# A change to a kernel

A Trainium2 kernel in raw Bass. Each change is traced through the code before it is run; then its result is given, and at the end why.

## The inputs

From the reference program:

~~~python
D_MODEL = 1024
BATCH = 1
SEQ = 512
DEPTH = 1
N_META = 16
D_CONV_GRP = D_MODEL
CONV_WIDTH = 3
CONV_HEADS = 8
SSD_HEADS = 16
SSD_HEAD_DIM = 64
D_SSD = SSD_HEADS * SSD_HEAD_DIM
SSD_GROUPS = 4
D_STATE = 128
SSD_CONV = 4
CHUNK = 128
D_MIX = D_CONV_GRP + D_SSD
SSD_XBC = D_SSD + 2 * SSD_GROUPS * D_STATE
D_IN_PROJ = 3 * D_CONV_GRP + D_SSD + SSD_XBC + SSD_HEADS
N_EXPERTS = 32
TOP_K = 4
D_FF = D_MODEL
SWIGLU_ALPHA = 1.702
SWIGLU_LIMIT = 7.0
MOE_BLOCK = 128
EPS = 1e-5
kernel_name = "hymba_conv_ssd_moe_layer"
_drawn_inputs = setup_inputs
def setup_inputs(seed: int = 0) -> dict:
    key = jax.random.key(seed)
    ks = jax.random.split(key, 24)
    f32 = jnp.float32
    nrm = lambda k, shp, s: jax.random.normal(k, shp, f32) * s
    dt = jnp.exp(jax.random.uniform(ks[9], (DEPTH, SSD_HEADS), f32)
                 * (jnp.log(0.1) - jnp.log(0.001)) + jnp.log(0.001))
    return {
        "x": nrm(ks[0], (BATCH, SEQ, D_MODEL), 1.0),
        "meta_tokens": nrm(ks[1], (N_META, D_MODEL), 1.0),
        "norm_mix_w": 1.0 + nrm(ks[2], (DEPTH, D_MODEL), 0.02),
        "w_in": nrm(ks[3], (DEPTH, D_MODEL, D_IN_PROJ), D_MODEL ** -0.5),
        "conv_short_w": nrm(ks[4], (DEPTH, CONV_WIDTH, D_CONV_GRP), CONV_WIDTH ** -0.5),
        "conv_norm_w": 1.0 + nrm(ks[5], (DEPTH, D_CONV_GRP), 0.02),
        "ssd_conv_w": nrm(ks[6], (DEPTH, SSD_CONV, SSD_XBC), SSD_CONV ** -0.5),
        "ssd_conv_b": nrm(ks[7], (DEPTH, SSD_XBC), 0.01),
        "ssd_dt_bias": dt + jnp.log(-jnp.expm1(-dt)),
        "ssd_a_log": jnp.log(jax.random.uniform(ks[8], (DEPTH, SSD_HEADS), f32, 1.0, 16.0)),
        "ssd_d": 1.0 + nrm(ks[10], (DEPTH, SSD_HEADS), 0.1),
        "ssd_norm_w": 1.0 + nrm(ks[11], (DEPTH, D_SSD), 0.02),
        "w_out": nrm(ks[12], (DEPTH, D_MIX, D_MODEL), D_MIX ** -0.5),
        "norm_ffn_w": 1.0 + nrm(ks[13], (DEPTH, D_MODEL), 0.02),
        "router_w": nrm(ks[14], (DEPTH, D_MODEL, N_EXPERTS), D_MODEL ** -0.5),
        "router_b": nrm(ks[15], (DEPTH, N_EXPERTS), 0.01),
        "w_gate_up": nrm(ks[16], (DEPTH, N_EXPERTS, D_MODEL, 2 * D_FF), D_MODEL ** -0.5),
        "b_gate_up": nrm(ks[17], (DEPTH, N_EXPERTS, 2 * D_FF), 0.01),
        "w_down": nrm(ks[18], (DEPTH, N_EXPERTS, D_FF, D_MODEL), D_FF ** -0.5),
        "b_down": nrm(ks[19], (DEPTH, N_EXPERTS, D_MODEL), 0.01),
        "norm_final_w": 1.0 + nrm(ks[20], (D_MODEL,), 0.02),
    }
def setup_inputs(seed=0):
    import zlib
    import numpy as np
    out = dict(_drawn_inputs(seed))
    spreads = {}
    factors = {'b_gate_up': 8.0, 'b_down': 8.0, 'norm_final_w': 2.946}
    for name, (base, spread) in spreads.items():
        noise = np.random.default_rng([zlib.crc32(name.encode()), seed]).standard_normal(out[name].shape)
        drawn = base * np.exp(spread * noise) if base else spread * noise
        out[name] = __import__('jax').numpy.asarray(drawn.astype(out[name].dtype))
    for name, factor in factors.items():
        out[name] = (out[name] * factor).astype(out[name].dtype)
    return out
~~~

## The kernel

This version passes the check below. Parts that the changes do not touch are left out, as marked.

~~~python
from contextlib import ExitStack
import numpy as np
import concourse.bass as bass
from concourse import mybir
F32 = mybir.dt.float32
F32R = mybir.dt.float32r
BF16 = mybir.dt.bfloat16
I32 = mybir.dt.int32
U32 = mybir.dt.uint32
ALU = mybir.AluOpType
ACT = mybir.ActivationFunctionType
AX_X = mybir.AxisListType.X
ds = bass.ds
P = 128
D = 1024
KC = D // P
META = 16
SEQ = 512
LEN = META + SEQ
TT = SEQ // P
HEADS, HD = 16, 64
GROUPS = 4
PER_GROUP = HEADS // GROUPS
XBC_TILES = 16
EXPERTS, TOPK = 32, 4
EPS = 1e-5
ALPHA, LIMIT = 1.702, 7.0
BLOCK = 96
BLOCKS_MAX = -(-SEQ // BLOCK)
CAPACITY = BLOCKS_MAX * BLOCK
# ... lines 31 to 39 stand in the diff
PAR = {}
_n = 0
# ... lines 42 to 46 left out
class Steps:
    def __init__(self, eng, sem):
        self.eng, self.sem, self.before, self.n = eng, sem, 0, 0
    def done(self, ins):
        ins.then_inc(self.sem, 1)
        self.n += 1
    def settled(self):
        self.eng.wait_ge(self.sem, self.before + self.n)
    def enter(self, i, per):
        self.start, self.per = self.before + self.n, per
        self.before, self.n = i * per + self.start, 0
# ... lines 58 to 64 stand in the diff
            return ctx.enter_context(nc.semaphore(name))
        def sb(name, shape, dt=F32):
            return ctx.enter_context(nc.sbuf_tensor(name, shape, dt))
        acs_d = nc.dram_tensor("acs_scratch", [TT, HEADS, P], F32).ap()
# ... lines 69 to 78 stand in the diff
        w_hi = sb("w_hi", [P, 2, KC * P], F32R)
        w_lo = sb("w_lo", [P, 2, KC * P], F32R)
# ... lines 81 to 88 stand in the diff
            n = int(np.prod(shape))
            v = region[:, at:at + n]
            if len(shape) == 2:
                v = v.rearrange("p (a b) -> p a b", a=shape[0])
            if len(shape) == 3:
                v = v.rearrange("p (a b c) -> p a b c", a=shape[0], b=shape[1])
            return v
# ... lines 96 to 118 left out
        h2 = view(reg_a, 0, TT, D)
        w_ffn, w_fin = view(reg_k, 0, D), view(reg_k, D, D)
# ... lines 121 to 127 stand in the diff
        logit = view(reg_a, 4864, EXPERTS)
        flag = view(reg_a, 4928, EXPERTS, BLOCKS_MAX - 1)
        cum = view(reg_a, 5120, EXPERTS * (BLOCKS_MAX - 1))
        hit = view(reg_a, 5312, EXPERTS * (BLOCKS_MAX - 1))
        hit2 = view(reg_a, 5504, EXPERTS * (BLOCKS_MAX - 1))
# ... lines 133 to 148 stand in the diff
        wdt = sb("wdt", [P, KC * HEADS])
        dtk = sb("dtk", [P, (TT + 1) * 80])
        dec = sb("dec", [P, HEADS])
        ident = sb("ident", [P, P])
# ... lines 153 to 171 left out
        pos_f = sb("pos_f", [P, TT * TOPK])
        pos_i = sb("pos_i", [P, TT * TOPK], U32)
# ... lines 174 to 182 stand in the diff
        w_in = [sem(f"w_in{s}") for s in range(SLOTS)]
        consts = sem("consts")
# ... lines 185 to 189 left out
        tile_done, free_a, free_b = sem("tile_done"), sem("free_a"), sem("free_b")
# ... lines 191 to 201 left out
        yz_ready, group_done, ys_ready = sem("yz_ready"), sem("group_done"), sem("ys_ready")
# ... lines 203 to 205 left out
        wout_used = sem("wout_used")
        n2T_done, n2T_ready, logit_done, top_ready, gate_e, m_ready = (
# ... lines 208 to 218 stand in the diff
            [sem(f"yk_in{n}") for n in range(3)], sem("o_sum"), sem("o_ms"), sem("o_ready"), sem("out_out"))
        yk_half = [sem("yk_half_first"), sem("yk_half_last")]
# ... lines 221 to 224 left out
        B_TILES, B_USES = 6, 8
        TD_B = XBC_TILES
        TD_C = TD_B + B_USES * TT
# ... lines 228 to 233 left out
        LAST_TILE = [2, 3, 4, 5, 6, 7, 0, 1]
# ... lines 235 to 247 stand in the diff
            return par[:, ds(PAR[name] + at, n)]
        block = ctx.enter_context(nc.Block())
        @block.sync
        def _(sp):
            for n in range(4):
                sp.dma_start(nT[:, 2 * n:2 * n + 2, :], xT_d[:, 2 * n:2 * n + 2, :]).then_inc(xT_in[n], 16)
                if n == 0:
                    sp.dma_start(par[:, :], par_d).then_inc(par_in, 16)
            sp.dma_start(slot(0)[:, 0:KC * 256], win_d[0]).then_inc(w_in[0], 16)
            sp.dma_start(wdt[:, :], wdt_d).then_inc(par_in, 16)
            sp.dma_start(slot(1)[:, 0:KC * 256], win_d[1]).then_inc(w_in[1], 16)
            sp.dma_start(rw[:, :], rw_d).then_inc(router_in, 16)
            sp.dma_start(rb[:, :], rb_d).then_inc(router_in, 16)
            def hold(sem, value):
                sp.wait_ge(sem, value)
                sp.sem_inc(sp_passed, 1)
# ... lines 264 to 287 left out
            for s in range(4):
                if s < 3:
                    sp.wait_ge(wl_ready, WT_B + B_TILES * (TT - 1) + 4 + s)
                sp.dma_start(slot(s)[:, 0:KC * 256], win_d[8 + 3 * TT + s]).then_inc(w_in[s], 16)
            sp.wait_ge(y_done, TT)
            def wout(r, s):
                sp.dma_start(slot(s)[:, 0:2 * D], wout_d[r]).then_inc(w_in[s], 16)
# ... lines 295 to 300 left out
            sp.dma_start(reg_k[:, :], rows_d).then_inc(rows_in, 16)
# ... lines 302 to 307 stand in the diff
            for m in range(TT):
                sp.wait_ge(n2_ready, m + 1)
                sp.dma_start(n2_d[m * P:(m + 1) * P, :], n2b[:, m % 2, :]).then_inc(n2_out[m % 2], 16)
                if m + 2 < TT:
                    sp.dma_start(x_res[:, m % 2, :], xrow_d[(m + 2) * P:(m + 3) * P, :]).then_inc(x_res_in[m % 2], 16)
                if m == 2:
                    for n in range(8):
# ... lines 315 to 317 left out
                        else:
                            q = n % SLOTS
                            sp.dma_start(slot(q), moe_d[0, q]).then_inc(w_in[q], 16)
# ... lines 321 to 323 left out
            sp.dma_start(blocks[0:1, 2 * EXPERTS:2 * LIST],
# ... lines 325 to 353 stand in the diff
                    for hf in range(2):
                        sp.dma_start(yk[:, 2 * hf:2 * hf + 2, :], rows[:, 2 * hf:2 * hf + 2, :]
                                     ).then_inc(yk_in[0] if hf == 0 else yk_half[m // (TT - 1)], 16)
            for m in range(TT):
                sp.wait_ge(o_ready, m + 1)
                sp.dma_start(out_d[m * P:(m + 1) * P, :], o_sb[m]).then_inc(out_out, 16)
            sp.wait_ge(out_out, 16 * TT)
        @block.gpsimd
        def _(pool):
# ... lines 363 to 367 left out
            steps.done(g.memset(ones_bf[:, :], 1.0))
# ... lines 369 to 374 stand in the diff
            g.affine_select(out=mask[:, :], in_=mask[:, :], compare_op=ALU.is_ge, fill=0.0, base=0,
                            pattern=[[1, P]], channel_multiplier=-1).then_inc(consts, 1)
            g.affine_select(out=lt_bf[:, :], in_=ones_bf[:, :], compare_op=ALU.is_gt, fill=0.0, base=0,
                            pattern=[[1, P]], channel_multiplier=-1).then_inc(consts, 1)
# ... lines 379 to 386 left out
            g.iota(v3[:, :, :, 0], pattern=[[P, TT], [0, TOPK]], base=0, channel_multiplier=1).then_inc(consts, 1)
            g.iota(v3[:, :, :, 1], pattern=[[P, TT], [SEQ, TOPK]], base=0, channel_multiplier=1).then_inc(consts, 1)
            b2 = blocks[:, 0:2 * EXPERTS].rearrange("p (e t) -> p e t", t=2)
            g.iota(b2[:, :, 0], pattern=[[CAPACITY, EXPERTS]], base=0, channel_multiplier=0).then_inc(consts, 1)
            g.iota(b2[:, :, 1], pattern=[[1, EXPERTS]], base=0, channel_multiplier=0).then_inc(consts, 1)
            pool.dma_start(table_d.rearrange("(p r) t -> p (r t)", p=P), pad_tile).then_inc(table_filled, 16)
            def hold(*waits):
                for sem, value in waits:
                    pool.wait_ge(sem, value)
                pool.sem_inc(pool_passed, 1)
            pool.wait_ge(xbc_ready, XBC_TILES)
            g.tensor_copy(chunk, xbc[:, :, META:META + P]).then_inc(chunk_ready, 1)
            with pool.Fori(1, TT) as i:
                hold((state_ready, i + 1))
                g.tensor_copy(chunk, xbc[:, :, ds(i * P + META, P)]).then_inc(chunk_ready, 1)
            pool.wait_ge(table_filled, 16)
            pool.wait_ge(consts, 12)
            for m in range(TT):
# ... lines 405 to 408 left out
                for k in range(TOPK):
                    c = m * TOPK + k
                    g.indirect_dma_start(out=table_d, out_offset=bass.IndirectOffsetOnAxis(ap=pos_i[:, c:c + 1], axis=0),
                                         in_=val[:, 2 * c:2 * c + 2], in_offset=None).then_inc(table_out, 16)
            steps.settled()
            pool.wait_ge(table_out, 16 * TT * TOPK)
            for s in n2_out:
                pool.wait_ge(s, 16 * TT // 2)
            def gather():
# ... lines 418 to 442 stand in the diff
            a = nc.scalar
# ... lines 444 to 451 left out
            for c in range(KC):
                act.wait_ge(norm_ready, c + 1)
                a.copy(n_hi[:, c, :], nT[:, c, :]).then_inc(nh_ready, 1)
            def split(n, done, s, t, here=None):
                if here is not None:
                    act.wait_ge(w_in[s], here)
                if done is not None:
                    act.wait_ge(tile_done, done)
# ... lines 460 to 469 left out
            for c in range(TT + 1):
                lo, hi = (0, META) if c == 0 else (META + (c - 1) * P, META + c * P)
                a.activation(t3[0:HEADS, lo:hi], t2[0:HEADS, lo:hi], ACT.Exp, scale=-1.0,
                             bias=t2[0:HEADS, hi - 1:hi]).then_inc(wend_e, 1)
# ... lines 474 to 529 left out
            for k in range(KC):
# ... lines 531 to 545 left out
                if g >= 2:
                    act.wait_ge(ys_ready, 2 * g - 2)
# ... lines 548 to 551 left out
            def root(m):
                act.wait_ge(h2_ready, m + 1)
                a.activation(junk, h2[:, m, :], ACT.Square, accum_out=small[:, m:m + 1]).then_inc(h2_ss, 1)
                act.wait_ge(rs_raw, GROUPS + 1 + m)
                a.activation(small[:, m:m + 1], small[:, m:m + 1], ACT.Sqrt).then_inc(rs_root, 1)
            def route(m):
                act.wait_ge(n2T_done, m + 1)
                act.wait_ge(logit_done, m)
                a.copy(n2T.rearrange("p c t -> p (c t)"),
                       bank[:, 2 * m:2 * m + 2, :].rearrange("p a b -> p (a b)")).then_inc(n2T_ready, 1)
# ... lines 562 to 567 stand in the diff
            root(2)
            route(1)
            route(2)
            root(3)
# ... lines 572 to 612 stand in the diff
                a.activation(junk, o_sb[m], ACT.Square, accum_out=small[:, m:m + 1]).then_inc(h2_ss, 1)
# ... lines 614 to 616 left out
        def _(dve):
# ... lines 618 to 620 left out
            def rooted(base=None):
                roots[0] += 1
                dve.wait_ge(rs_root, roots[0] if base is None else base)
# ... lines 624 to 661 left out
            for c in range(TT + 1):
                lo, hi = (0, META) if c == 0 else (META + (c - 1) * P, META + c * P)
# ... lines 664 to 690 left out
            v.tensor_tensor(xw[0:META, :, :], bank[0:META, 4:6, :].rearrange("p a (h d) -> p (a h) d", d=HD),
                            dtk[0:META, 32:48].unsqueeze(2).to_broadcast([META, HEADS, HD]), ALU.mult).then_inc(meta_x, 1)
            dve.wait_ge(meta_done, 1)
            v.tensor_copy(state.rearrange("p h d -> p (h d)"),
# ... lines 695 to 700 stand in the diff
                    return i * 4 + FREE0 + n
# ... lines 702 to 855 left out
            def place(m):
# ... lines 857 to 861 left out
                steps.settled()
                pm = pos_f[:, m * TOPK:(m + 1) * TOPK]
# ... lines 864 to 869 stand in the diff
            residual(2)
# ... lines 871 to 892 left out
            for n, what in enumerate((blk_base, blk_expert)):
                steps.done(v.tensor_tensor(hit2, hit, what[:, :], ALU.mult))
# ... lines 895 to 901 stand in the diff
                    c = m * TOPK + k
                    if k == 0:
                        ins = v.tensor_scalar(gm[:, m, :], onehot[:, c, :], gates[:, c:c + 1], None, ALU.mult)
                    else:
                        ins = v.scalar_tensor_tensor(gm[:, m, :], onehot[:, c, :], gates[:, c:c + 1], gm[:, m, :],
                                                     ALU.mult, ALU.add)
# ... lines 908 to 947 stand in the diff
                b = 2 * (m % 2)
                v.tensor_tensor(h2[:, m, :], h2[:, m, :], bank[:, b:b + 2, :].rearrange("p a b -> p (a b)"), ALU.add
# ... lines 950 to 977 left out
        def _(pe):
            mm = nc.tensor.matmul
            def wtile(s, c, t):
                return slot(s)[:, (t * KC + c) * P:(t * KC + c + 1) * P]
# ... lines 982 to 1010 left out
            for c in range(TT + 1):
                lo, hi = (0, META) if c == 0 else (META + (c - 1) * P, META + c * P)
# ... lines 1013 to 1028 left out
            with pe.Fori(0, TT) as i:
# ... lines 1030 to 1067 left out
                for t in range(2):
                    pe.wait_ge(sq_ready, i * 2 + (KC + 1 + t))
                    pe.wait_ge(free[t], i * 4 + FREE0 + 3)
                    mm(pair(t, 0, SEQ), ones[:, :], sqb[:, t, 0:SEQ], start=True, stop=True).then_inc(tile_done, 1)
# ... lines 1072 to 1078 left out
            for k in range(KC):
# ... lines 1080 to 1082 left out
                pe.wait_ge(free[k % 2], FREE_C + k // 2)
                for c in range(KC):
# ... lines 1085 to 1090 stand in the diff
            pe.wait_ge(state_ready, TT + 1)
# ... lines 1092 to 1100 left out
            def wout_here(r):
                pe.wait_ge(w_in[WOUT_SLOT[r]], 16 * WOUT_USE[r])
# ... lines 1103 to 1165 left out
            pe.sem_inc(out_done, 1)
# ... lines 1167 to 1169 left out
            def x_transposes(n):
                pe.wait_ge(x_in, n * 16)
# ... lines 1172 to 1174 left out
                ins.then_inc(xtr_done, 1)
            pe.wait_ge(gm_ready, 1)
            for m in range(TT):
# ... lines 1178 to 1205 stand in the diff
                if m >= 2:
                    pe.wait_ge(bias_added, m - 1)
# ... lines 1208 to 1211 left out
def kernel(**inputs):
# ... lines 1213 to 1233 left out
    w_in = a["w_in"][0]
# ... lines 1235 to 1239 left out
    win = np.stack([tiled(np.concatenate([w_in[:, m:m + P], w_in[:, n:n + P]], axis=1)) for m, n in pairs])
    wdt = chunks(w_in[:, 6 * D:6 * D + HEADS]).reshape(P, -1)
# ... lines 1242 to 1258 stand in the diff
    args = [nc.dram_tensor(k, x.shape, mybir.dt.from_np(x.dtype), kind="ExternalInput").ap() for k, x in arrays.items()]
    out = nc.dram_tensor("out_0", (SEQ, D), F32, kind="ExternalOutput").ap()
# ... lines 1261 to 1263 left out
~~~

## The check

Each version is built for the chip and then run in the instruction-level simulator with its race detector on. The run must end, and the outputs must be finite and agree with the reference within bounds. A version can fail by a data race, a semaphore race, a deadlock, NaN or inf, wrong values, a read of memory that it has not written, or a refusal by the build. The simulator fills memory that was never written with NaN and refuses most reads of bytes that still belong to an earlier tile.

## Change 1, to the kernel above

~~~diff
--- before.py
+++ after.py
@@ -31,9 +31,14 @@
 LIST = 2 * EXPERTS
 PAD = 4096
 GU, DN = 8, 4
-PIECE = KC * 256 + 4
-SPLIT_AFTER = [(), (), (), (), (0,), (1, 2), (3,), ()]
+PIECE = KC * 256
 PIECES = GU + DN
+BUFFERS = 3
+POOL_PIECES = (5, 10)
+N_POOL = len(POOL_PIECES)
+N_DVE = PIECES - N_POOL
+FF_HALF = 512
+DUMP = TOPK * SEQ
 SLOTS = 6
 HALF = LEN // 2
 CHALF = (SEQ + 4) // 2
@@ -58,7 +63,7 @@
     def leave(self, times):
         assert self.n == self.per, (self.n, self.per)
         self.before, self.n = self.start + self.per * times, 0
-def build(nc, xT_d, xrow_d, par_d, wdt_d, win_d, wout_d, rows_d, rw_d, rb_d, moe_d, bd_d, out_d):
+def build(nc, xT_d, xrow_d, par_d, wdt_d, win_d, wout_d, rows_d, rw_d, rb_d, moe_d, bgu_d, bd_d, out_d):
     ctx = ExitStack()
     with ctx:
         def sem(name):
@@ -69,10 +74,13 @@
         n2_d = nc.dram_tensor("n2_scratch", [SEQ, D], F32).ap()
         table_d = nc.dram_tensor("slot_table", [EXPERTS * CAPACITY, 2], I32).ap()
         list_d = nc.dram_tensor("block_list", [EXPERTS, 2], I32).ap()
-        yk_d = nc.dram_tensor("expert_rows", [TOPK * SEQ, D], F32).ap()
+        yk_d = nc.dram_tensor("expert_rows", [DUMP + BLOCK, D], F32).ap()
         ring = sb("ring", [P, SLOTS * PIECE])
         reg_a = sb("reg_a", [P, XBC_TILES * LEN])
-        reg_vcs = sb("reg_vcs", [P, (2 + 2 * KC) * SEQ])
+        with nc.sbuf_tensor("reg_vcs", [P, (2 + 2 * KC) * SEQ], F32) as reg_vcs:
+            pass
+        moe_r = sb("moe_r", [P, 3200], F32R)
+        moe_f = sb("moe_f", [P, (2 + 2 * KC) * SEQ - 3200])
         reg_v, reg_cs = reg_vcs[:, 0:2 * SEQ], reg_vcs[:, 2 * SEQ:]
         n_hi = sb("n_hi", [P, KC, LEN], F32R)
         n_lo = sb("n_lo", [P, KC, LEN], F32R)
@@ -81,8 +89,10 @@
         reg_k = sb("reg_k", [P, XBC_TILES * P])
         reg_x = sb("reg_x", [P, 2 * D])
         reg_b = sb("reg_b", [P, 2 * D])
-        reg_t = sb("reg_t", [P, 2 * 532])
-        reg_q = sb("reg_q", [P, 2 * LEN])
+        with nc.sbuf_tensor("reg_tq", [P, 2 * 532 + 2 * LEN], F32) as reg_tq:
+            pass
+        bias_r = sb("bias_r", [P, 2 * 532 + 2 * LEN], F32R)
+        reg_t, reg_q = reg_tq[:, 0:2 * 532], reg_tq[:, 2 * 532:]
         def slot(s):
             return ring[:, s * PIECE:(s + 1) * PIECE]
         def view(region, at, *shape):
@@ -121,7 +131,7 @@
         x_res = view(reg_x, 0, 2, D)
         n2b = view(reg_b, 0, 2, D)
         n2T = view(reg_v, 0, KC, P)
-        junk = view(reg_q, 0, D)
+        junk = view(reg_a, 7360, D)
         onehot = view(reg_a, 4096, TT * TOPK, EXPERTS)
         posb = view(reg_a, 4608, TT, EXPERTS)
         picked = view(reg_a, 4736, TOPK, EXPERTS)
@@ -133,16 +143,15 @@
         gm = view(reg_a, 5696, TT, EXPERTS)
         b_down = view(reg_a, 5824, D)
         gT = view(reg_a, 6848, TT, P)
-        xg = view(reg_cs, 0, D)
-        xT = view(reg_cs, 1024, KC, BLOCK)
-        actT = view(reg_cs, 1792, KC, BLOCK)
-        DOWN_N, DOWN_BUFFERS = 3, 5
-        n_parts = [t[:, :, :].rearrange("p c l -> p (c l)") for t in (n_hi, n_lo)]
-        act_hi, act_lo = (view(t, DOWN_N * D, KC, BLOCK) for t in n_parts)
-        glu = view(reg_cs, 3328, 2, BLOCK)
-        lin = view(reg_cs, 3520, 2, BLOCK)
-        sig = view(reg_cs, 3712, 2, BLOCK)
-        y_sb = view(reg_cs, KC * SEQ, D)
+        xg = view(moe_f, 0, D)
+        y_sb = view(moe_f, 1024, D)
+        glu, sig, lin, actv = (view(moe_f, 2048 + n * FF_HALF, FF_HALF) for n in range(4))
+        x_hi, x_lo, act_hi, act_lo = (view(moe_r, n * KC * BLOCK, KC, BLOCK) for n in range(4))
+        sel = view(moe_r, 4 * KC * BLOCK, BLOCK)
+        bias_raw = reg_tq[0:64, 0:2 * D]
+        bias_hl = bias_r[0:64, 0:2 * D]
+        parts = [[t[:, :, :].rearrange("p c l -> p (c l)") for t in pair_] for pair_ in ((n_hi, w_hi), (n_lo, w_lo))]
+        wp_hi, wp_lo = ([part[0][:, 0:2 * D], part[0][:, 2 * D:4 * D], part[1][:, 0:2 * D]] for part in parts)
         yk = view(ring, 0, 3 * TOPK, D)
         o_sb = [view(r, n * D, D) for r in (reg_b, reg_x) for n in range(2)]
         par = sb("par", [P, PAR_W])
@@ -174,9 +183,11 @@
         val = sb("val", [P, TT * TOPK * 2], I32)
         more_f = sb("more_f", [P, 4])
         more_i = sb("more_i", [P, 4], I32)
-        blocks = sb("blocks", [P, 2 * LIST + 2], I32)
+        blocks = sb("blocks", [P, 2 * LIST + 6], I32)
         idx_next = sb("idx_next", [P, 2], I32)
         idx_now = sb("idx_now", [P, 2], I32)
+        idx_prev = sb("idx_prev", [P, 2], I32)
+        sel_of = sb("sel_of", [P, EXPERTS])
         bank = ctx.enter_context(nc.psum_tensor("bank", [P, 8, 512], F32))
         xT_in = [sem(f"xT_in{n}") for n in range(4)]
         par_in, rows_in, router_in = sem("par_in"), sem("rows_in"), sem("router_in")
@@ -208,11 +219,16 @@
             sem("n2T_done"), sem("n2T_ready"), sem("logit_done"), sem("top_ready"), sem("gate_e"), sem("m_ready"))
         rank_done, pos_ready, table_out, list_ready, list_out, list_in = (
             sem("rank_done"), sem("pos_ready"), sem("table_out"), sem("list_ready"), sem("list_out"), sem("list_in"))
-        idx_in, idx_moved, x_in, xtr_done, xT_ready = (
-            sem("idx_in"), sem("idx_moved"), sem("x_in"), sem("xtr_done"), sem("xT_ready"))
-        gu_done, gu_free, sig_ready, act_ready = sem("gu_done"), sem("gu_free"), sem("sig_ready"), sem("act_ready")
-        ah_ready, al_ready, dh_ready, dl_ready = sem("ah_ready"), sem("al_ready"), sem("dh_ready"), sem("dl_ready")
-        d_done, y_ready, y_out = sem("d_done"), sem("y_ready"), sem("y_out")
+        idx_in, idx_moved, x_in, xtr_done, xh_ready, xT_ready = (
+            sem("idx_in"), sem("idx_moved"), sem("x_in"), sem("xtr_done"), sem("xh_ready"), sem("xT_ready"))
+        sel_base, sel_ready, bias_in, bias_temp, bias_ready = (
+            sem("sel_base"), sem("sel_ready"), sem("bias_in"), sem("bias_temp"), sem("bias_ready"))
+        hi_ready, lo_dve, lo_pool, hi_used, piece_used = (
+            sem("hi_ready"), sem("lo_dve"), sem("lo_pool"), sem("hi_used"), sem("piece_used"))
+        gu_done, gu_free, glu_ready, sig_ready, act_ready = (
+            sem("gu_done"), sem("gu_free"), sem("glu_ready"), sem("sig_ready"), sem("act_ready"))
+        atr_done, ah_ready, al_ready = sem("atr_done"), sem("ah_ready"), sem("al_ready")
+        d_done, y_ready, y_out, y_room = sem("d_done"), sem("y_ready"), sem("y_out"), sem("y_room")
         bd_in, gm_ready, gmT_done, gmT_ready, bias_done, bias_added = (
             sem("bd_in"), sem("gm_ready"), sem("gmT_done"), sem("gmT_ready"), sem("bias_done"), sem("bias_added"))
         yk_in, o_sum, o_ms, o_ready, out_out = (
@@ -235,13 +251,10 @@
         HELD = [11, 11, 6, 2, 2, 2]
         Z_AT = [(0, 0), (1, 0), (0, 1), (1, 1), (2, 0), (2, 1), (3, 0), (3, 1)]
         Z_USE = [9, 9, 5, 1]
-        def down(kind, c):
-            b = c % DOWN_BUFFERS
-            if b >= DOWN_N:
-                return (w_hi, w_lo)[kind][:, b - DOWN_N, :]
-            return n_parts[kind][:, b * D:(b + 1) * D]
-        def down_piece(c):
-            return slot((GU + c // 2) % SLOTS)[:, c % 2 * D:(c % 2 + 1) * D]
+        def dve_count(q):
+            return sum(n not in POOL_PIECES for n in range(q + 1))
+        def pool_count(q):
+            return sum(n in POOL_PIECES for n in range(q + 1))
         def pair(k, hf, n):
             return bank[:, 2 * (k % 2) + hf, 0:n]
         def col(name, at, n=1):
@@ -302,6 +315,9 @@
             for m in range(2):
                 sp.dma_start(x_res[:, m, :], xrow_d[m * P:(m + 1) * P, :]).then_inc(x_res_in[m], 16)
             sp.dma_start(b_down[0:EXPERTS, :], bd_d).then_inc(bd_in, 16)
+            sp.wait_ge(ys_ready, 2 * GROUPS)
+            for n in range(2):
+                sp.dma_start(bias_raw[n * EXPERTS:(n + 1) * EXPERTS, :], bgu_d).then_inc(bias_in, 16)
             for r in (6, 7):
                 sp.wait_ge(wout_used, r - 5)
                 wout(r, WOUT_SLOT[r])
@@ -325,29 +341,29 @@
                          list_d.rearrange("(o q) t -> o (q t)", o=1)).then_inc(list_in, 16)
             def pieces(j, e, first):
                 for q in range(first, PIECES):
-                    if q >= SLOTS:
-                        hold(gu_free, j * GU + q - SLOTS + 1)
-                    elif q < 2:
-                        hold(gu_free, j * GU - 1 + q)
+                    back, before = (j, q - SLOTS) if q >= SLOTS else (j - 1, q + PIECES - SLOTS)
+                    if before in POOL_PIECES:
+                        hold(lo_pool, back * N_POOL + pool_count(before))
                     else:
-                        hold(dl_ready, j * KC - KC + 2 * (q - 1))
+                        hold(lo_dve, back * N_DVE + dve_count(before))
                     sp.dma_start(slot(q % SLOTS), moe_d[ds(e, 1), q].rearrange("o p w -> (o p) w")
                                  ).then_inc(w_in[q % SLOTS], 16)
             pieces(0, 0, SLOTS)
             with sp.Fori(1, EXPERTS) as j:
                 pieces(j, j, 0)
             sp.wait_ge(list_in, 16)
-            n_blocks = sp.value_load(blocks[0:1, 2 * LIST:2 * LIST + 1], min_val=EXPERTS, max_val=LIST - 1)
+            n_blocks = sp.value_load(blocks[0:1, 2 * LIST + 4:2 * LIST + 5], min_val=EXPERTS, max_val=LIST - 1)
             with sp.If(n_blocks > EXPERTS):
                 with sp.Fori(EXPERTS, n_blocks) as j:
                     e = sp.value_load(blocks[0:1, ds(2 * j + 1, 1)], min_val=0, max_val=EXPERTS - 1)
                     pieces(j, e, 0)
-            hold(dl_ready, n_blocks * KC)
-            hold(y_out, n_blocks * 16)
+            hold(lo_dve, n_blocks * N_DVE)
+            hold(lo_pool, n_blocks * N_POOL)
+            hold(y_out, n_blocks * 16 + 16)
             for m in range(TT):
                 if m >= 3:
                     sp.wait_ge(o_sum, m - 2)
-                rows = yk_d.rearrange("(k t) d -> t k d", k=TOPK)[m * P:(m + 1) * P]
+                rows = yk_d[0:DUMP].rearrange("(k t) d -> t k d", k=TOPK)[m * P:(m + 1) * P]
                 if 0 < m < TT - 1:
                     sp.dma_start(yk[:, m % 3 * TOPK:(m % 3 + 1) * TOPK, :], rows).then_inc(yk_in[m % 3], 16)
                 else:
@@ -369,6 +385,7 @@
             steps.done(g.memset(pk[:, :], 0.0))
             steps.done(g.memset(pad_tile, PAD))
             steps.done(g.memset(blocks[:, :], 0))
+            steps.done(g.iota(idx_prev[:, :], pattern=[[0, 2]], base=DUMP, channel_multiplier=1))
             steps.settled()
             g.affine_select(out=ident[:, :], in_=ident[:, :], compare_op=ALU.not_equal, fill=1.0, base=0,
                             pattern=[[-1, P]], channel_multiplier=1).then_inc(consts, 1)
@@ -418,25 +435,46 @@
                 g.indirect_dma_start(out=xg[0:BLOCK, :], out_offset=None, in_=n2_d,
                                      in_offset=bass.IndirectOffsetOnAxis(ap=idx_next[0:BLOCK, 0:1].bitcast(U32), axis=0),
                                      bounds_check=SEQ - 1, oob_is_err=False).then_inc(x_in, 16)
+            def scatter():
+                g.indirect_dma_start(out=yk_d, in_=y_sb[0:BLOCK, :], in_offset=None,
+                                     out_offset=bass.IndirectOffsetOnAxis(ap=idx_prev[0:BLOCK, 1:2].bitcast(U32), axis=0),
+                                     bounds_check=DUMP + BLOCK - 1, oob_is_err=False).then_inc(y_out, 16)
             pool.dma_start(idx_next[0:BLOCK, :], table_d[0:BLOCK, :]).then_inc(idx_in, 16)
             pool.wait_ge(idx_in, 16)
             gather()
             pool.wait_ge(list_in, 16)
-            n_blocks = pool.value_load(blocks[0:1, 2 * LIST:2 * LIST + 1], min_val=EXPERTS, max_val=LIST - 1)
+            n_blocks = pool.value_load(blocks[0:1, 2 * LIST + 4:2 * LIST + 5], min_val=EXPERTS, max_val=LIST - 1)
+            pool.wait_ge(sel_base, 1)
+            g.tensor_copy(sel[0:64, :], sel_of[0:64, 0:1].to_broadcast([64, BLOCK])).then_inc(sel_ready, 1)
+            pool.wait_ge(x_in, 16)
+            steps.done(g.tensor_copy(idx_now[0:BLOCK, :], idx_next[0:BLOCK, :]))
+            steps.settled()
+            pool.sem_inc(y_room, 1)
             with pool.Fori(0, n_blocks) as j:
-                hold((x_in, j * 16 + 16))
-                g.tensor_copy(idx_now[0:BLOCK, :], idx_next[0:BLOCK, :]).then_inc(idx_moved, 1)
-                hold((idx_moved, j + 1))
+                def low(q):
+                    hold((hi_ready, j * PIECES + q + 1), (piece_used, j * PIECES + q + 1))
+                    g.tensor_tensor(wp_lo[q % BUFFERS], slot(q % SLOTS), wp_hi[q % BUFFERS].bitcast(F32), ALU.subtract
+                                    ).then_inc(lo_pool, 1)
                 base = pool.value_load(blocks[0:1, ds(2 * j + 2, 1)], min_val=0, max_val=EXPERTS * CAPACITY - BLOCK)
                 pool.dma_start(idx_next[0:BLOCK, :], table_d[ds(base, BLOCK), :]).then_inc(idx_in, 16)
                 hold((idx_in, j * 16 + 32), (xtr_done, j + 1))
                 gather()
                 hold((y_ready, j + 1))
-                g.indirect_dma_start(out=yk_d, in_=y_sb[0:BLOCK, :], in_offset=None,
-                                     out_offset=bass.IndirectOffsetOnAxis(ap=idx_now[0:BLOCK, 1:2].bitcast(U32), axis=0),
-                                     bounds_check=TOPK * SEQ - 1, oob_is_err=False).then_inc(y_out, 16)
-                hold((y_out, j * 16 + 16))
-            hold((x_in, n_blocks * 16 + 16))
+                scatter()
+                hold((hi_used, j * PIECES + BUFFERS + 1))
+                e = pool.value_load(blocks[0:1, ds(2 * j + 3, 1)], min_val=0, max_val=EXPERTS - 1)
+                g.tensor_copy(sel[0:64, :], sel_of[0:64, ds(e, 1)].to_broadcast([64, BLOCK])).then_inc(sel_ready, 1)
+                hold((y_out, j * 16 + 16), (x_in, j * 16 + 32))
+                pool.sem_inc(y_room, 1)
+                g.tensor_copy(idx_prev[0:BLOCK, :], idx_now[0:BLOCK, :]).then_inc(idx_moved, 1)
+                hold((idx_moved, j * 2 + 1))
+                g.tensor_copy(idx_now[0:BLOCK, :], idx_next[0:BLOCK, :]).then_inc(idx_moved, 1)
+                for q in POOL_PIECES:
+                    low(q)
+                hold((idx_moved, j * 2 + 2))
+            hold((y_ready, n_blocks + 1))
+            scatter()
+            hold((y_out, n_blocks * 16 + 16))
         @block.scalar
         def _(act):
             steps = Steps(act, act_steps)
@@ -562,6 +600,11 @@
                 act.wait_ge(top_ready, m + 1)
                 a.activation(gates[:, m * TOPK:(m + 1) * TOPK], top[:, 0:TOPK], ACT.Exp, bias=small[:, 4:5],
                              accum_out=small[:, 5:6]).then_inc(gate_e, 1)
+            act.wait_ge(bias_in, 32)
+            act.wait_ge(piece_used, BUFFERS)
+            a.copy(wp_hi[0][0:64, :], bias_raw).then_inc(bias_temp, 1)
+            act.wait_ge(bias_temp, 1)
+            a.copy(bias_hl[0:EXPERTS, :], wp_hi[0][0:EXPERTS, :].bitcast(F32)).then_inc(bias_ready, 1)
             root(0)
             root(1)
             route(0)
@@ -572,41 +615,45 @@
             route(3)
             def x_transposed(n):
                 act.wait_ge(xtr_done, n)
-                for hf in range(2):
-                    ins = a.copy(xT[:, 4 * hf:4 * hf + 4, :].rearrange("p c t -> p (c t)"),
-                                 bank[:, 6 + hf, 0:4 * BLOCK])
-                ins.then_inc(xT_ready, 1)
+                a.copy(x_hi.rearrange("p (a c) t -> p a (c t)", a=2), bank[:, 6:8, 0:4 * BLOCK]).then_inc(xh_ready, 1)
+            def y_evict(count):
+                act.wait_ge(d_done, count)
+                act.wait_ge(y_room, count)
+                a.copy(y_sb[0:BLOCK, :], bank[0:BLOCK, 4:6, :].rearrange("p a b -> p (a b)")).then_inc(y_ready, 1)
             act.wait_ge(gmT_done, 1)
             a.copy(gT[0:EXPERTS].rearrange("p m t -> p (m t)"), bank[0:EXPERTS, 5, :]).then_inc(gmT_ready, 1)
             x_transposed(1)
             act.wait_ge(list_in, 16)
-            n_blocks = act.value_load(blocks[0:1, 2 * LIST:2 * LIST + 1], min_val=EXPERTS, max_val=LIST - 1)
+            n_blocks = act.value_load(blocks[0:1, 2 * LIST + 4:2 * LIST + 5], min_val=EXPERTS, max_val=LIST - 1)
             with act.Fori(0, n_blocks) as j:
                 def high(q):
-                    act.wait_ge(act_ready, j * GU + q + 1)
-                    a.copy(act_hi[:, q, :], actT[:, q, :]).then_inc(ah_ready, 1)
-                def weights_high(c):
-                    s = (GU + c // 2) % SLOTS
-                    act.wait_ge(w_in[s], j * 32 + 16 * (HELD[s] + 2))
-                    if c >= DOWN_BUFFERS:
-                        act.wait_ge(d_done, j * KC + c - DOWN_BUFFERS + 1)
-                    a.copy(down(0, c), down_piece(c)).then_inc(dh_ready, 1)
-                for q in range(GU):
-                    act.wait_ge(gu_free, j * GU + q + 1)
-                    a.activation(sig[:, q % 2, :], glu[:, q % 2, :], ACT.Sigmoid, scale=ALPHA).then_inc(sig_ready, 1)
-                    if q >= 1:
-                        high(q - 1)
-                    for c in SPLIT_AFTER[q]:
-                        weights_high(c)
-                high(GU - 1)
-                weights_high(4)
+                    act.wait_ge(w_in[q % SLOTS], j * 32 + 16 * (HELD[q % SLOTS] + 1 + q // SLOTS))
+                    act.wait_ge(hi_used, j * PIECES + q + 1)
+                    a.copy(wp_hi[q % BUFFERS], slot(q % SLOTS)).then_inc(hi_ready, 1)
+                def gate(h):
+                    act.wait_ge(glu_ready, j * 2 + h + 1)
+                    a.activation(sig[0:BLOCK, :], glu[0:BLOCK, :], ACT.Sigmoid, scale=ALPHA).then_inc(sig_ready, 1)
+                def act_transposed(h):
+                    act.wait_ge(atr_done, j * 2 + h + 1)
+                    a.copy(act_hi[:, 4 * h:4 * h + 4, :].rearrange("p c t -> p (c t)"), bank[:, 6 + h, 0:4 * BLOCK]
+                           ).then_inc(ah_ready, 1)
+                high(0)
+                high(1)
+                y_evict(j + 1)
+                for q in range(2, 6):
+                    high(q)
+                gate(0)
+                high(6)
+                high(7)
+                act_transposed(0)
+                high(8)
+                high(9)
+                gate(1)
+                high(10)
+                act_transposed(1)
+                high(11)
                 x_transposed(j + 2)
-                for c in range(5, KC):
-                    weights_high(c)
-                act.wait_ge(d_done, j * KC + KC)
-                for hf in range(2):
-                    ins = a.copy(y_sb[0:BLOCK, hf * 512:(hf + 1) * 512], bank[0:BLOCK, 4 + hf, :])
-                ins.then_inc(y_ready, 1)
+            y_evict(n_blocks + 1)
             a.activation(small[:, 7:8], ones[:, 0:1], ACT.Sqrt).then_inc(rs_root, 1)
             for m in range(TT):
                 act.wait_ge(o_sum, m + 1)
@@ -695,6 +742,8 @@
                           bank[:, 4:6, :].rearrange("p a b -> p (a b)")).then_inc(state_ready, 1)
             dve.wait_ge(table_filled, 16)
             dve.wait_ge(consts, 12)
+            v.tensor_tensor(sel_of[0:64, :], ident[0:64, 0:EXPERTS], ident[0:64, EXPERTS:2 * EXPERTS], ALU.add
+                            ).then_inc(sel_base, 1)
             with dve.Fori(0, TT) as i:
                 steps.enter(i, 12)
                 def freed(n):
@@ -864,6 +913,9 @@
                 steps.done(v.tensor_reduce(pm, picked, AX_X, ALU.add))
                 steps.settled()
                 v.tensor_copy(pos_i[:, m * TOPK:(m + 1) * TOPK], pm).then_inc(pos_ready, 1)
+            dve.wait_ge(bias_temp, 1)
+            v.tensor_tensor(bias_hl[EXPERTS:64, :], bias_raw[EXPERTS:64, :], wp_hi[0][EXPERTS:64, :].bitcast(F32),
+                            ALU.subtract).then_inc(bias_ready, 1)
             residual(0)
             residual(1)
             choose(0)
@@ -895,7 +947,7 @@
                 steps.settled()
                 steps.done(v.tensor_reduce(more_f[:, n:n + 1], hit2, AX_X, ALU.add))
                 steps.settled()
-            steps.done(v.tensor_copy(blocks[0:1, 2 * LIST:2 * LIST + 1], more_f[0:1, 2:3]))
+            steps.done(v.tensor_copy(blocks[0:1, 2 * LIST + 4:2 * LIST + 5], more_f[0:1, 2:3]))
             v.tensor_copy(more_i[:, 0:2], more_f[:, 0:2]).then_inc(list_ready, 1)
             for k in range(TOPK):
                 for m in range(TT):
@@ -908,40 +960,49 @@
                 steps.done(ins)
                 steps.settled()
             dve.sem_inc(gm_ready, 1)
+            def x_low(n):
+                dve.wait_ge(xh_ready, n)
+                v.tensor_tensor(x_lo.rearrange("p (a c) t -> p a (c t)", a=2), bank[:, 6:8, 0:4 * BLOCK],
+                                x_hi.rearrange("p (a c) t -> p a (c t)", a=2).bitcast(F32), ALU.subtract
+                                ).then_inc(xT_ready, 1)
+            dve.sem_inc(gu_free, 2)
+            x_low(1)
             dve.wait_ge(list_in, 16)
-            n_blocks = dve.value_load(blocks[0:1, 2 * LIST:2 * LIST + 1], min_val=EXPERTS, max_val=LIST - 1)
+            n_blocks = dve.value_load(blocks[0:1, 2 * LIST + 4:2 * LIST + 5], min_val=EXPERTS, max_val=LIST - 1)
             with dve.Fori(0, n_blocks) as j:
-                steps.enter(j, 2 * GU)
+                steps.enter(j, 2)
                 def low(q):
-                    dve.wait_ge(ah_ready, j * GU + q + 1)
-                    v.tensor_tensor(act_lo[:, q, :], actT[:, q, :], act_hi[:, q, :].bitcast(F32), ALU.subtract
-                                    ).then_inc(al_ready, 1)
-                def weights_low(c):
-                    dve.wait_ge(dh_ready, j * KC + c + 1)
-                    v.tensor_tensor(down(1, c), down_piece(c), down(0, c).bitcast(F32), ALU.subtract).then_inc(dl_ready, 1)
-                for q in range(GU):
-                    bias = slot(q % SLOTS)[:, KC * 256:KC * 256 + 2]
-                    dve.wait_ge(gu_done, j * GU + q + 1)
-                    if q >= 2:
-                        dve.wait_ge(act_ready, j * GU + q - 1)
-                    v.tensor_scalar(glu[:, q % 2, :], bank[:, q % 2, 0:BLOCK], bias[:, 0:1], LIMIT, ALU.add, ALU.min)
-                    v.tensor_scalar(lin[:, q % 2, :], bank[:, q % 2, BLOCK:2 * BLOCK], bias[:, 1:2], LIMIT,
-                                    ALU.add, ALU.min).then_inc(gu_free, 1)
-                    dve.wait_ge(gu_free, j * GU + q + 1)
-                    steps.done(v.tensor_scalar(lin[:, q % 2, :], lin[:, q % 2, :], -LIMIT, 1.0, ALU.max, ALU.add))
-                    dve.wait_ge(sig_ready, j * GU + q + 1)
-                    steps.done(v.tensor_tensor(glu[:, q % 2, :], glu[:, q % 2, :], sig[:, q % 2, :], ALU.mult))
+                    dve.wait_ge(hi_ready, j * PIECES + q + 1)
+                    dve.wait_ge(piece_used, j * PIECES + q + 1)
+                    v.tensor_tensor(wp_lo[q % BUFFERS], slot(q % SLOTS), wp_hi[q % BUFFERS].bitcast(F32), ALU.subtract
+                                    ).then_inc(lo_dve, 1)
+                def swiglu(h):
+                    dve.wait_ge(gu_done, j * 2 + h + 1)
+                    v.tensor_scalar(glu[0:BLOCK, :], bank[0:BLOCK, 2 * h, :], LIMIT, None, ALU.min).then_inc(glu_ready, 1)
+                    v.tensor_scalar(lin[0:BLOCK, :], bank[0:BLOCK, 2 * h + 1, :], -LIMIT, LIMIT, ALU.max, ALU.min
+                                    ).then_inc(gu_free, 1)
+                    dve.wait_ge(gu_free, j * 2 + h + 3)
+                    steps.done(v.scalar_tensor_tensor(lin[0:BLOCK, :], lin[0:BLOCK, :], 1.0, glu[0:BLOCK, :],
+                                                      ALU.add, ALU.mult))
                     steps.settled()
-                    v.tensor_tensor(actT[:, q, :], glu[:, q % 2, :], lin[:, q % 2, :], ALU.mult).then_inc(act_ready, 1)
-                    if 1 <= q < GU - 1:
-                        low(q - 1)
-                    for c in SPLIT_AFTER[q]:
-                        weights_low(c)
-                low(GU - 2)
-                weights_low(4)
-                low(GU - 1)
-                for c in range(5, KC):
-                    weights_low(c)
+                    dve.wait_ge(sig_ready, j * 2 + h + 1)
+                    v.tensor_tensor(actv[0:BLOCK, :], lin[0:BLOCK, :], sig[0:BLOCK, :], ALU.mult).then_inc(act_ready, 1)
+                def act_low(h):
+                    dve.wait_ge(ah_ready, j * 2 + h + 1)
+                    v.tensor_tensor(act_lo[:, 4 * h:4 * h + 4, :].rearrange("p c t -> p (c t)"), bank[:, 6 + h, 0:4 * BLOCK],
+                                    act_hi[:, 4 * h:4 * h + 4, :].rearrange("p c t -> p (c t)").bitcast(F32),
+                                    ALU.subtract).then_inc(al_ready, 1)
+                for q in range(5):
+                    low(q)
+                swiglu(0)
+                low(6)
+                act_low(0)
+                for q in range(7, 10):
+                    low(q)
+                swiglu(1)
+                act_low(1)
+                low(11)
+                x_low(j + 2)
                 steps.leave(n_blocks)
             for m in range(TT):
                 dve.wait_ge(bias_done, m + 1)
@@ -1085,6 +1146,9 @@
                     ins = mm3(pair(k, 0, SEQ), k, c, META, SEQ)
                 ins.then_inc(tile_done, 1)
             group_squares(2)
+            pe.wait_ge(tile_done, TD_C + KC)
+            pe.sem_inc(hi_used, BUFFERS)
+            pe.sem_inc(piece_used, BUFFERS)
             pe.wait_ge(free_a, FREE_C + 4)
             pe.wait_ge(free_b, FREE_C + 4)
             pe.wait_ge(y_free, TT)
@@ -1178,28 +1242,72 @@
                 ins = nc.tensor.transpose(bank[0:EXPERTS, 5, m * P:(m + 1) * P], gm[:, m, :], ident[:, :])
             ins.then_inc(gmT_done, 1)
             pe.wait_ge(list_in, 16)
-            n_blocks = pe.value_load(blocks[0:1, 2 * LIST:2 * LIST + 1], min_val=EXPERTS, max_val=LIST - 1)
+            n_blocks = pe.value_load(blocks[0:1, 2 * LIST + 4:2 * LIST + 5], min_val=EXPERTS, max_val=LIST - 1)
             x_transposes(1)
+            pe.sem_inc(d_done, 1)
+            pe.wait_ge(bias_ready, 2)
             with pe.Fori(0, n_blocks) as j:
+                def products(q, x, w, u, stop):
+                    for hf in range(2):
+                        if q < GU:
+                            c, out = q % 4 * 2 + u, bank[0:BLOCK, q // 4 * 2 + hf, :]
+                            first = False
+                        else:
+                            c, out = (q - GU) * 2 + u, bank[0:BLOCK, 4 + hf, :]
+                            first = c == 0 and x is act_hi and w is wp_hi
+                        ins = mm(out, x[:, c, :], w[q % BUFFERS][:, u * D + hf * 512:u * D + (hf + 1) * 512],
+                                 start=first, stop=stop)
+                    return ins
+                def piece(q, between=None):
+                    hi, lo = (x_hi, x_lo) if q < GU else (act_hi, act_lo)
+                    pe.wait_ge(hi_ready, j * PIECES + q + 1)
+                    for u in range(2):
+                        products(q, hi, wp_hi, u, False)
+                        ins = products(q, lo, wp_hi, u, False)
+                        if u == 0 and between is not None:
+                            between()
+                    ins.then_inc(hi_used, 1)
+                    if q in POOL_PIECES:
+                        pe.wait_ge(lo_pool, j * N_POOL + pool_count(q))
+                    else:
+                        pe.wait_ge(lo_dve, j * N_DVE + dve_count(q))
+                    for u in range(2):
+                        ins = products(q, hi, wp_lo, u, q in (3, 7, 11) and u == 1)
+                    ins.then_inc(piece_used, 1)
+                    return ins
+                def act_transposes(h):
+                    pe.wait_ge(act_ready, j * 2 + h + 1)
+                    for c in range(4):
+                        ins = nc.tensor.transpose(bank[:, 6 + h, c * BLOCK:(c + 1) * BLOCK],
+                                                  actv[0:BLOCK, c * P:(c + 1) * P], ident[0:BLOCK, 0:BLOCK])
+                    ins.then_inc(atr_done, 1)
                 pe.wait_ge(xT_ready, j + 1)
-                for q in range(GU):
-                    pe.wait_ge(w_in[q % SLOTS], j * 32 + 16 * (HELD[q % SLOTS] + 1 + q // SLOTS))
-                    if q >= 2:
-                        pe.wait_ge(gu_free, j * GU + q - 1)
-                    for t in range(2):
-                        for c in range(KC):
-                            ins = mm(bank[:, q % 2, t * BLOCK:(t + 1) * BLOCK], wtile(q % SLOTS, c, t), xT[:, c, :],
-                                     start=c == 0, stop=c == KC - 1)
-                    ins.then_inc(gu_done, 1)
+                pe.wait_ge(sel_ready, j + 1)
+                pe.wait_ge(gu_free, j * 2 + 2)
+                for b in range(4):
+                    h, hf = b // 2, b % 2
+                    mm(bank[0:BLOCK, b, :], sel[0:64, :], bias_hl[:, hf * D + h * 512:hf * D + (h + 1) * 512],
+                       start=True, stop=False)
+                for q in range(4):
+                    piece(q)
+                pe.wait_ge(piece_used, j * PIECES + 4 + BUFFERS)
+                pe.sem_inc(gu_done, 1)
+                for q in range(4, 6):
+                    piece(q)
+                act_transposes(0)
+                for q in range(6, 8):
+                    piece(q)
+                pe.wait_ge(piece_used, j * PIECES + 8 + BUFFERS)
+                pe.sem_inc(gu_done, 1)
+                pe.wait_ge(al_ready, j * 2 + 1)
+                piece(8)
+                piece(9, lambda: act_transposes(1))
+                pe.wait_ge(al_ready, j * 2 + 2)
+                piece(10)
                 x_transposes(j + 2)
-                for c in range(KC):
-                    pe.wait_ge(al_ready, j * GU + c + 1)
-                    pe.wait_ge(dl_ready, j * KC + c + 1)
-                    for n, (x, kind) in enumerate(((act_hi, 0), (act_hi, 1), (act_lo, 0))):
-                        for hf in range(2):
-                            ins = mm(bank[0:BLOCK, 4 + hf, :], x[:, c, :], down(kind, c)[:, hf * 512:(hf + 1) * 512],
-                                     start=c == 0 and n == 0, stop=c == KC - 1 and n == 2)
-                    ins.then_inc(d_done, 1)
+                piece(11)
+                pe.wait_ge(piece_used, j * PIECES + 12 + BUFFERS)
+                pe.sem_inc(d_done, 1)
             pe.wait_ge(gmT_ready, 1)
             pe.wait_ge(bd_in, 16)
             for m in range(TT):
@@ -1242,17 +1350,15 @@
     wout = a["w_out"][0].reshape(8, 2, P, D).transpose(0, 2, 1, 3).reshape(8, P, 2 * D)
     rows = np.broadcast_to(np.concatenate([a["norm_ffn_w"][0], a["norm_final_w"]]), (P, 2 * D))
     moe = np.zeros((EXPERTS, PIECES, P, PIECE), np.float32)
-    wgu = a["w_gate_up"][0].reshape(EXPERTS, KC, P, 2, GU, P)
-    moe[:, :GU, :, :KC * 256].reshape(EXPERTS, GU, P, 2, KC, P)[...] = wgu.transpose(0, 4, 2, 3, 1, 5)
-    bgu = a["b_gate_up"][0].reshape(EXPERTS, 2, GU, P)
-    moe[:, :GU, :, KC * 256:KC * 256 + 2] = bgu.transpose(0, 2, 3, 1)
+    wgu = a["w_gate_up"][0].reshape(EXPERTS, 4, 2, P, 2, 2, 512)
+    moe[:, :GU].reshape(EXPERTS, 2, 4, P, 2, 2, 512)[...] = wgu.transpose(0, 5, 1, 3, 2, 4, 6)
     wdn = a["w_down"][0].reshape(EXPERTS, DN, 2, P, D)
-    moe[:, GU:, :, :2 * D].reshape(EXPERTS, DN, P, 2, D)[...] = wdn.transpose(0, 1, 3, 2, 4)
+    moe[:, GU:].reshape(EXPERTS, DN, P, 2, D)[...] = wdn.transpose(0, 1, 3, 2, 4)
     arrays = {
         "xT": chunks(tokens.T), "xrow": x, "par": par, "wdt": wdt, "w_in": win, "w_out": wout, "rows": rows,
         "router_w": chunks(a["router_w"][0]).reshape(P, -1),
         "router_b": np.broadcast_to(a["router_b"][0], (P, EXPERTS)), "moe": moe,
-        "b_down": a["b_down"][0],
+        "b_gate_up": a["b_gate_up"][0], "b_down": a["b_down"][0],
     }
     arrays = {f"in_{k}": np.ascontiguousarray(x) for k, x in arrays.items()}
     nc = bacc.Bacc("TRN2", target_bir_lowering=False, num_devices=1)
~~~

### Trace

1. Hunks in order.
 - Constants: `PIECE` becomes 2048, and `BUFFERS = 3`, `POOL_PIECES = (5, 10)`, `DUMP = 2048` are new.
 - `build` takes `bgu_d`. `yk_d` gains 96 rows.
 - `reg_vcs` is allocated, released and covered by `moe_r` (F32R) and `moe_f`. `reg_tq` is covered the same way by `bias_r`.
 - `junk` moves into `reg_a`. There are new views for x, act, `sel`, bias, and three hi/lo weight buffers `wp_hi`/`wp_lo` over n_hi/w_hi and n_lo/w_lo.
 - `blocks` is wider, and `idx_prev`, `sel_of` and new semaphores appear.
 - SP: bias loads, and slot reuse gated on `lo_dve`/`lo_pool`.
 - Pool: a delayed scatter, `sel`, and two low splits per block.
 - Scalar: `high`, `gate`, `act_transposed`, `y_evict`. Vector: `low`, `swiglu`, `act_low`, `x_low`. PE: `piece` with hi and lo products in banks 0-3 and 4-5, transposes in 6-7.
 - Host: the weights are re-laid.

2. Sizes. `moe_r` holds 4·768 + 96 = 3168 of 3200 words. `moe_f` is 9216 − 3200 = 6016, and its views end at 2048 + 4·512 = 4096. `yk` needs 12·1024 = 12288 words, exactly 6·2048. `junk` ends at 8384 of 8448 and begins at 7360, where `gT` (6848 + 512) ends. Each hi part has 4224 words for two buffers of 2048, and w_hi has 2048 for the third. All fit.

3. Host layout. `moe[:, :GU]` is indexed (h, pair, partition, u, hf, 512). PE reads `w[..][:, u * D + hf * 512:...]` with `c = q % 4 * 2 + u` into bank `q // 4 * 2 + hf`, so piece 5 is h=1, chunks 2 and 3. This agrees. The bias column `hf * D + h * 512` agrees with gate-then-up order. Both reshapes only split axes, so the assignments reach `moe`.

4. Bias path. ACT copies `bias_raw` into `wp_hi[0][0:64]` and then, after `bias_temp`, writes rows 0-31. DVE writes rows 32-63 after `bias_temp`. The two halves use disjoint partitions, and PE waits `bias_ready` 2. `sel` picks rows e and e+32, giving hi + lo. Could `high(0)` overwrite `wp_hi[0]` under the DVE read? ACT reaches it after `gmT_done`, which follows `gm_ready`, later on DVE. That closes the question. Last users of `reg_t`/`reg_q` are in omitted lines.

5. Delayed scatter. `idx_prev` starts at 2048 + p, so trip 0 writes dump rows 2048-2143, in bounds. Trip j scatters block j−1, then `y_out` j·16+16 is awaited before `idx_prev` is rewritten. `y_room` is 1 before the loop and j+2 after trip j, while `y_evict(j + 1)` needs j+1. Last, `y_evict(n_blocks + 1)` needs n+1, which has arrived. Indices and counts agree.

6. Deadlock, first trip. `hi_used` and `piece_used` start at 3. `high(0)` needs 1, and PE piece 0 needs `hi_ready` 1. Then `lo_dve` 1 is awaited; DVE `low(0)` needs `hi_ready` 1 and `piece_used` 1. Pool reaches `low(5)` after `y_ready` 1 (ACT, after `high(1)`), `hi_used` 4 and its own DMAs. `swiglu(0)` needs `gu_done` 1, set once `piece_used` is 7, meaning pieces 0-3 whose lows precede it on DVE. `gate(1)` follows `high(9)`, and `swiglu(1)` follows `low(9)`. No cycle appears.

7. Slot reuse on SP: piece 6 waits for low(0), and piece 11 waits `lo_pool` for 5. Each low follows its high by `hi_ready`, so the ring slot has lost both readers. Closed.

8. PSUM. Banks 0-1 are read by `swiglu(0)` while PE fills 2-3, and reuse waits `gu_free` j·2+2. Banks 4-5 are written from piece 8, after `al_ready`, which follows `act_transposed(0)`, later on ACT than `y_evict`. Banks 6-7: `x_transposes(j + 2)` follows `al_ready` j·2+2. DVE takes one PSUM input per instruction, and Pool takes none. These accesses are separated.

9. Weight buffers: who reads `wp_hi[b]`? PE, through the hi products, and also the split: `v.tensor_tensor(wp_lo[q % BUFFERS], slot(q % SLOTS), wp_hi[q % BUFFERS].bitcast(F32), ALU.subtract)`. Who rewrites it? `a.copy(wp_hi[q % BUFFERS], slot(q % SLOTS))`, after `act.wait_ge(hi_used, j * PIECES + q + 1)`. Does that wait cover both readers?

10. Run q = 3, j = 0. It writes buffer 0 once `hi_used` ≥ 4, that is the initial 3 plus piece 0's increment. In `piece(0)` that is `ins.then_inc(hi_used, 1)` on the last x_lo·wp_hi product. Only after it comes `pe.wait_ge(lo_dve, j * N_DVE + dve_count(q))`. So `hi_used` 4 says nothing about `low(0)`.
 DVE's `low(0)` starts at `hi_ready` 1, as PE does, and reads all 2048 columns of `wp_hi[0]`. The w_in wait for slot 3 is met by a preload.

11. Could another chain order `low(0)` before `high(3)`? On ACT between them stand `high(1)`, `y_evict(1)` and `high(2)`. Their waits are w_in, the initial `hi_used` values, `d_done` 1 (given before the loop), and `y_room` 1 (given by Pool's prologue). None comes from DVE after `low(0)`. No chain exists.

12. Other trips. `high(4)` against `low(1)`: `hi_used` 5 implies PE passed the wait on low 0, not low 1, so it is open. `high(5)` against `low(2)` is open likewise. `high(6)`, `high(7)` follow `gate(0)`, whose `glu_ready` comes after lows 0-4 on DVE, so they are ordered. `high(8)` against Pool's `low(5)`: `act_transposed(0)` comes after piece 5 on PE, ordered. `high(9)` against `low(6)`: `hi_used` again precedes the low wait, and `act_transposed(0)` depends on `swiglu(0)`, not `low(6)`, so it is open. `high(10)`, `high(11)` follow `gate(1)`, after lows 7-9. In the next trip `high(2)` follows `y_evict`, whose `d_done` follows all twelve pieces. Four pairs per block remain unordered, in every trip.

13. Does the hardware order them by itself? The Trainium skill's overview says engines run in parallel and meet only through semaphores, and that unsynced access to the same memory is a real hazard. ACT and DVE have separate SBUF ports, so nothing blocks the write.

14. For `wp_lo`, `low(q)` waits `piece_used` j·12+q+1, attached to the last product that reads the lo buffer; that side is guarded.

15. Weighing: sizes, layout, counts, banks and wait cycles close on the printed lines. What remains is a write-after-read in SBUF: ACT's `high(3)` into `wp_hi[0]` against DVE's `low(0)` read, repeated for pieces 4, 5 and 9. The missing order holds on every schedule, and the first block meets it, before any output could show wrong values. The forecast is that the race detector reports a data race on the n_hi bytes.

Verdict before the run: it fails with a data race (chance of passing: 6 in 100).

### Result

The version failed with a data race.

~~~text
RaceCondition: Single-core race (core 0)
WRITE(n_hi) without proper synchronization with prior op READ(n_hi) which is DVE instruction #497, but this WRITE is only synchronized with DVE instructions through #496.
Prior Instruction I-2274 : DVE TensorTensor wait:S[piece_used]>=R[DVE_tmp_2270] out=[dt.float32r@n_lo_set:[[4224, 128], [1, 2048]]] in=[dt.float32@ring_set:[[12288, 128], [1, 2048]], dt.float32@n_hi_set:[[4224, 128], [1, 2048]]] op=AluOpType.subtract  update:S[lo_dve]++1
Current Instruction I-1179 : ACT TensorCopy wait:S[hi_used]>=R[Activation_tmp_1176] out=[dt.float32r@n_hi_set:[[4224, 128], [1, 2048]]] in=[dt.float32@ring_set+6144:[[12288, 128], [1, 2048]]]  update:S[hi_ready]++1
~~~

## Trying a fix

Steps 10 and 12 found it: I-1179, reading ring offset 6144, is `high(3)`, and I-2274, DVE #497, is `low(0)`. `high` has to wait for the low split of piece q − 3 too; one line in it serves pieces 3, 4, 5 and 9.

~~~diff
--- before.py
+++ after.py
@@ -630,4 +630,6 @@
                     act.wait_ge(w_in[q % SLOTS], j * 32 + 16 * (HELD[q % SLOTS] + 1 + q // SLOTS))
                     act.wait_ge(hi_used, j * PIECES + q + 1)
+                    if q >= BUFFERS and q - BUFFERS not in POOL_PIECES:
+                        act.wait_ge(lo_dve, j * N_DVE + dve_count(q - BUFFERS))
                     a.copy(wp_hi[q % BUFFERS], slot(q % SLOTS)).then_inc(hi_ready, 1)
                 def gate(h):
~~~

`high(3)` now needs `lo_dve` 1, pieces 4 and 5 need 2 and 3, and piece 9 needs 6, which `low(6)` supplies. Piece 8 keeps its order through `act_transposed(0)`; pieces 0 to 2 follow earlier waits. Each awaited low needs only earlier highs and finished PE pieces, so no wait cycle appears. The remaining risk is a later fault hidden by the early stop, in left-out lines or in the final phase; passing is likely. Chance of passing: 83 in 100.

The patched version passed the check.

The pass confirms that the added `lo_dve` wait closes the race in the simulator; the patched version was not run on a chip. It cures the fault. For pieces 6, 7, 10 and 11 the wait is redundant. Posting `hi_used` after PE's low wait is another place, untried. "only earlier highs" is false: `low(6)` also follows `swiglu(0)`, which waits `sig_ready`, and `low(7)` and `low(8)` follow `act_low(0)`, which waits `ah_ready`. ACT posts these in `gate(0)` and `act_transposed(0)`, both before `high(9)`, so there is still no wait cycle.

## Why change 1 failed

The rule is that a buffer may be rewritten only after every reader has finished, and a semaphore covers just the work ordered before its increment. It comes from the code and from the Trainium skill's overview: engines run in parallel, and unsynchronised access to the same memory is a hazard.

Before the change, `weights_high` waited on `d_done`, which PE posted after its wait on `dl_ready`, so both readers were covered.

A chip could return wrong values: a late `low(0)` would subtract piece 3's high part.

The trace in hindsight. Steps 9 to 11 decided it: they named `wp_hi`'s second reader, put `hi_used` 4 before PE's wait on `lo_dve`, and found no other chain between `low(0)` and `high(3)`. The message's operands would also fit `low(6)` and `high(9)`, which use the same slots and buffer, but that pair comes later in the block. Step 12's four open pairs (3 against 0, 4 against 1, 5 against 2, 9 against 6) recount correctly; the failing run reports one pair, by order the first, and says nothing of the other three. The added wait in the patched version covers all four.

Step 4 left the last users of `reg_t` and `reg_q` to omitted lines, and step 10's preload of slot 3 rests partly on such lines. The passing run supports the closures on sizes, layout, counts and deadlock for the simulator only.

To carry over. When a buffer has more than one reader, here PE's products and the low split on DVE or Pool, check that the rewriting engine's waits, directly or through a chain of other waits, cover every reader. Where one semaphore is to stand for two readers, locate its increment relative to the wait that covers the second one; otherwise the writer needs another wait, as in the patch.
